# A change to a kernel

A Trainium2 kernel in Tile. Each change is traced through the code before it is run; then its result is given, and at the end why.

## The inputs

From the reference program:

~~~python
D_MODEL = 1024
BATCH = 1
SEQ = 512
DEPTH = 1
CHUNK = 64
HEAD_DIM = 64
N_HEADS_A = 8
N_HEADS_B = 8
WIDTH_A = N_HEADS_A * HEAD_DIM
WIDTH_B = N_HEADS_B * HEAD_DIM
LEFT_CHUNKS = 8
BAND = (LEFT_CHUNKS + 1) * CHUNK
MAX_REL = 128
N_REL = 2 * MAX_REL + 1
SB_BLOCK = 128
N_EXPERTS = 16
N_GROUPS = 4
EXPERTS_PER_GROUP = N_EXPERTS // N_GROUPS
TOP_K = 2
D_EXPERT = 512
ALPHA = (2 * DEPTH) ** 0.25
BETA_INIT = (8 * DEPTH) ** -0.25
LN_EPS = 1e-5
SPLIT_A = 3 * WIDTH_A
SPLIT_B = SPLIT_A + 3 * WIDTH_B
PROJ_COLS = SPLIT_B + 2 * D_MODEL
kernel_name = "hybrid_chunked_relpos_stickbreaking_grouped_moe_deepnorm"
_drawn_inputs = setup_inputs
def setup_inputs(seed: int = 0) -> dict:
    key = jax.random.key(seed)
    ks = jax.random.split(key, 16)
    f32 = jnp.float32
    col_scale = np.ones((PROJ_COLS,), np.float32)
    col_scale[2 * WIDTH_A:3 * WIDTH_A] = BETA_INIT
    col_scale[SPLIT_A + 2 * WIDTH_B:SPLIT_B] = BETA_INIT
    x = jax.random.normal(ks[0], (BATCH, SEQ, D_MODEL), f32)
    w_in = jax.random.normal(ks[1], (DEPTH, D_MODEL, PROJ_COLS), f32) * D_MODEL ** -0.5 * jnp.asarray(col_scale)
    rel_bias = jax.random.normal(ks[2], (DEPTH, N_HEADS_A, N_REL), f32) * 0.1
    w_up_a = jax.random.normal(ks[3], (DEPTH, WIDTH_A, D_MODEL), f32) * WIDTH_A ** -0.5 * BETA_INIT
    w_up_b = jax.random.normal(ks[4], (DEPTH, WIDTH_B, D_MODEL), f32) * WIDTH_B ** -0.5 * BETA_INIT
    w_out = jax.random.normal(ks[5], (DEPTH, D_MODEL, D_MODEL), f32) * D_MODEL ** -0.5 * BETA_INIT
    ln1_g = 1.0 + 0.02 * jax.random.normal(ks[6], (DEPTH, D_MODEL), f32)
    ln1_b = 0.02 * jax.random.normal(ks[7], (DEPTH, D_MODEL), f32)
    w_router = jax.random.normal(ks[8], (D_MODEL, N_EXPERTS), f32) * D_MODEL ** -0.5
    b_router = 0.01 * jax.random.normal(ks[9], (N_EXPERTS,), f32)
    w_gate = jax.random.normal(ks[10], (DEPTH, N_EXPERTS, D_MODEL, D_EXPERT), f32) * D_MODEL ** -0.5 * BETA_INIT
    w_up = jax.random.normal(ks[11], (DEPTH, N_EXPERTS, D_MODEL, D_EXPERT), f32) * D_MODEL ** -0.5 * BETA_INIT
    w_down = jax.random.normal(ks[12], (DEPTH, N_EXPERTS, D_EXPERT, D_MODEL), f32) * D_EXPERT ** -0.5 * BETA_INIT
    ln2_g = 1.0 + 0.02 * jax.random.normal(ks[13], (DEPTH, D_MODEL), f32)
    ln2_b = 0.02 * jax.random.normal(ks[14], (DEPTH, D_MODEL), f32)
    return {"x": x, "w_in": w_in, "rel_bias": rel_bias, "w_up_a": w_up_a, "w_up_b": w_up_b,
            "w_out": w_out, "ln1_g": ln1_g, "ln1_b": ln1_b, "w_router": w_router,
            "b_router": b_router, "w_gate": w_gate, "w_up": w_up, "w_down": w_down,
            "ln2_g": ln2_g, "ln2_b": ln2_b}
def setup_inputs(seed=0):
    import zlib
    import numpy as np
    out = dict(_drawn_inputs(seed))
    spreads = {}
    factors = {'rel_bias': 8.0, 'w_up_a': 4.006, 'b_router': 16.346, 'ln2_g': 7.529, 'ln2_b': 7.885}
    for name, (base, spread) in spreads.items():
        noise = np.random.default_rng([zlib.crc32(name.encode()), seed]).standard_normal(out[name].shape)
        drawn = base * np.exp(spread * noise) if base else spread * noise
        out[name] = __import__('jax').numpy.asarray(drawn.astype(out[name].dtype))
    for name, factor in factors.items():
        out[name] = (out[name] * factor).astype(out[name].dtype)
    return out
~~~

## The kernel

This version passes the check below. Parts that the changes do not touch are left out, as marked.

~~~python
from contextlib import ExitStack
import concourse.bass as bass
import concourse.tile as tile
from concourse import mybir
from concourse._compat import with_exitstack
F32 = mybir.dt.float32
F32R = mybir.dt.float32r
BF = mybir.dt.bfloat16
I32 = mybir.dt.int32
AF = mybir.ActivationFunctionType
OP = mybir.AluOpType
AX = mybir.AxisListType
P = 128
S = 512
D = 1024
KT = D // P
NT = S // P
HD = 64
NE = 16
DE = 512
CAP = 128
ALPHA = 2.0 ** 0.25
EPS = 1e-5
SCALE = HD ** -0.5
NEG = -1.0e30
BIG = 16384
TINY = 2.0 ** -126
NG = 8
NRAW = 23
NRAW3 = 11
AHEAD = 4
GATHERS = ((2, 1),), ((2, 1),), (), ((1, 0), (2, 1))
RAW1 = 2
EARLY = 2
RING = 4
NXG = 2
LASTP = 180
WARM = 8
WARM2 = 8
WARM3 = 4
WARM4 = 2
NWO1 = 2
@with_exitstack
def kernel_body(ctx: ExitStack, tc: tile.TileContext, xT, x, wq, wv, relr, wupa, wupb, wout,
                      ln1g, ln1b, wrt, brt, gbc, wg, wu, wd, ln2g, ln2b, out):
    nc = tc.nc
    PSUM = bass.MemoryType.PSUM
    def sb(name, bufs=1, side="left"):
        return tc.tile_pool(name=name, bufs=bufs, side=side, reuse_waits="tile")
    def ps(name):
        return tc.tile_pool(name=name, bufs=1, space=PSUM, reuse_waits="tile")
    const = ctx.enter_context(sb("const"))
    ring = ctx.enter_context(sb("ring"))
    dram = ctx.enter_context(tc.tile_pool(name="dram", bufs=1, space=bass.MemoryType.DRAM))
    ctx.enter_context(nc.allow_non_contiguous_dma(reason="row layouts"))
    x1d = dram.tile([S, D], F32, name="x1d")
    x1k = dram.tile([S, D], F32, name="x1k")
    jp = const.tile([P, P], I32, name="jp")
    nc.gpsimd.iota(jp, pattern=[[1, P]], base=0, channel_multiplier=-1)
    ident = const.tile([P, P], F32, name="ident")
    nc.vector.tensor_scalar(ident, jp, 0.0, None, op0=OP.is_equal)
    identb = const.tile([P, P], BF, name="identb")
    nc.vector.tensor_scalar(identb, jp, 0.0, None, op0=OP.is_equal)
    sbmask = const.tile([P, P], BF, name="sbmask")
    nc.vector.tensor_scalar(sbmask, jp, 0.0, NEG, op0=OP.is_ge, op1=OP.mult)
    tri = const.tile([P, P], BF, name="tri")
    nc.vector.tensor_scalar(tri, jp, 0.0, None, op0=OP.is_gt)
    mhalf = const.tile([P, 1], F32, name="mhalf")
    nc.gpsimd.memset(mhalf, -0.5)
    ones = const.tile([P, P], BF, name="ones")
    nc.gpsimd.memset(ones, 1.0)
    onesf = const.tile([P, P], F32, name="onesf")
    nc.gpsimd.memset(onesf, 1.0)
    slots = const.tile([P, P], F32, name="slots")
    nc.gpsimd.iota(slots, pattern=[[1, P]], base=1, channel_multiplier=0,
                   allow_small_or_imprecise_dtypes=True)
    off4 = const.tile([P, NT], F32, name="off4")
    nc.gpsimd.iota(off4, pattern=[[-P, NT]], base=1, channel_multiplier=0,
                   allow_small_or_imprecise_dtypes=True)
    c4 = const.tile([P, 4], F32, name="c4")
    nc.gpsimd.iota(c4, pattern=[[-1, 4]], base=4, channel_multiplier=0, allow_small_or_imprecise_dtypes=True)
    tie = const.tile([P, 4, 4], F32, name="tie")
    nc.gpsimd.iota(tie, pattern=[[-1, 4], [1, 4]], base=0, channel_multiplier=0, allow_small_or_imprecise_dtypes=True)
    nc.vector.tensor_scalar(tie, tie, 0.0, -TINY, op0=OP.is_lt, op1=OP.mult)
    tokf = const.tile([P, NT, NE], F32, name="tokf")
    nc.gpsimd.iota(tokf, pattern=[[P, NT], [0, NE]], base=BIG, channel_multiplier=1,
                   allow_small_or_imprecise_dtypes=True)
    part = const.tile([P, 1], BF, name="part")
    nc.gpsimd.iota(part, pattern=[[0, 1]], base=0, channel_multiplier=1, allow_small_or_imprecise_dtypes=True)
    aux = const.tile([P, NT], BF, name="aux")
    nc.gpsimd.iota(aux, pattern=[[P, NT]], base=-BIG, channel_multiplier=0,
                   allow_small_or_imprecise_dtypes=True)
    ordered, pe_order = [False], [False]
    def ko(ins):
        pe = pe_order[0] and ins.ins.engine == mybir.EngineType.PE
        return tc.keep_in_program_order(ins) if ordered[0] or pe else ins
    def split_hi(raw, eng="a"):
        hi = ring.tile([P, 1024], F32R, name="whi", bufs=RING)
        lo = ring.tile([P, 1024], F32R, name="wlo", bufs=RING)
        if eng == "a":
            ko(nc.scalar.activation(hi, raw, AF.Copy))
        else:
            ko(nc.vector.tensor_copy(hi, raw))
        return raw, hi, lo
    def split_lo(raw, hi, lo, eng="v"):
        e = nc.vector if eng == "v" else nc.gpsimd
        ko(e.tensor_tensor(lo, raw, hi.bitcast(F32), op=OP.subtract))
        return hi, lo
    def split(raw, eng="a", leng="v"):
        return split_lo(*split_hi(raw, eng), leng)
    def split_w(src):
        raw = raw1.tile([P, 1024], F32, name="raw", bufs=RAW1)
        nc.sync.dma_start(raw, src)
        return split(raw)
    def busy(o, n):
        for _ in range(n):
            ko(nc.tensor.matmul(o.rearrange("p (k f) -> p k f", k=4), ones, ones[:, None, :].to_broadcast([P, 4, P]),
                                start=True, stop=True))
    def mm3(o, ahi, alo, bhi, blo, start, stop):
        ko(nc.tensor.matmul(o, ahi, bhi, start=start, stop=False))
        ko(nc.tensor.matmul(o, ahi, blo, start=False, stop=False))
        ko(nc.tensor.matmul(o, alo, bhi, start=False, stop=stop))
    e_r1 = ExitStack()
    raw1 = e_r1.enter_context(sb("raw1", side="right"))
    e_o = ExitStack()
    opool = e_o.enter_context(sb("o", side="right"))
    e_x = ExitStack()
    xpool = e_x.enter_context(sb("xt", side="right"))
    e_g = ExitStack()
    gpool = e_g.enter_context(sb("gates", side="right"))
    e_at = ExitStack()
    at = e_at.enter_context(sb("at", side="right"))
    aps = e_at.enter_context(ps("aps"))
    xhi = xpool.tile([P, KT, S], F32R, name="xhi")
    xlo = xpool.tile([P, KT, S], F32R, name="xlo")
    VT = []
    OH = [opool.tile([P, 4, S], F32R, name=f"ohi{b}") for b in range(2)]
    OL = [opool.tile([P, 4, S], F32R, name=f"olo{b}") for b in range(2)]
    def load_x(c, first):
        raw = at.tile([P, 1024], F32, name="xr", bufs=2)
        if c == 0:
            w = raw1.tile([P, 1024], F32, name="raw", bufs=RAW1)
            hi = ring.tile([P, 1024], F32R, name="whi", bufs=RING)
            lo = ring.tile([P, 1024], F32R, name="wlo", bufs=RING)
            parts = [slice(0, 512), slice(512, 1024)]
        else:
            parts = [slice(0, 1024)]
        for k, cs in enumerate(parts):
            n = 2 // len(parts)
            nc.sync.dma_start(raw[:, cs].rearrange("p (k t) -> p k t", k=n),
                              xT[(2 * c + k) * P:(2 * c + k + n) * P].rearrange("(k p) t -> p k t", p=P))
            if c == 0:
                nc.scalar.dma_start(w[:, cs], first[:, cs])
        for k in range(2):
            cs = slice(k * 512, (k + 1) * 512)
            nc.scalar.activation(xhi[:, 2 * c + k], raw[:, cs], AF.Copy)
            nc.vector.tensor_tensor(xlo[:, 2 * c + k], raw[:, cs], xhi[:, 2 * c + k].bitcast(F32), op=OP.subtract)
            if c == 0:
                nc.scalar.activation(hi[:, cs], w[:, cs], AF.Copy)
                nc.vector.tensor_tensor(lo[:, cs], w[:, cs], hi[:, cs].bitcast(F32), op=OP.subtract)
        return (hi, lo) if c == 0 else None
    def values(b):
        VT.append(at.tile([P, NT, 512], F32, name=f"v{b}"))
        acc = [aps.tile([P, 512], F32, name="s" if i < 2 else "tp", bufs=2) for i in range(NT)]
        for c in range(4):
            w = load_x(c, wv[b, c]) if b == 0 else None
            hi, lo = w or split_w(wv[b, c])
            for k in range(2):
                for i in range(NT):
                    kt = 2 * c + k
                    ts = slice(i * P, (i + 1) * P)
                    mm3(acc[i], xhi[:, kt, ts], xlo[:, kt, ts], hi[:, k * 512:(k + 1) * 512],
                        lo[:, k * 512:(k + 1) * 512], kt == 0, kt == KT - 1)
        for i in range(NT):
            nc.scalar.activation(VT[b][:, i], acc[i], AF.Copy)
    def project(col, done, psum=None):
        st = {}
        def step(kt):
            if kt == 0:
                st["w"] = split_w(wq[col])
                st["o"] = psum() if psum else aps.tile([P, S], F32, name="pj", bufs=3)
            hi, lo = st["w"]
            cs = slice(kt * P, (kt + 1) * P)
            mm3(st["o"], hi[:, cs], lo[:, cs], xhi[:, kt], xlo[:, kt], kt == 0, kt == KT - 1)
            if kt == KT - 1:
                done(st["o"])
        return [lambda kt=kt: step(kt) for kt in range(KT)]
    def qk_proj(b, pr):
        heads = [[], []]
        sgn = -SCALE if b == 0 else SCALE
        def q_done(pq):
            for h in range(2):
                hs = slice(h * HD, (h + 1) * HD)
                q = at.tile([P, S], F32R, name="q", bufs=4)
                nc.scalar.activation(q[0:HD], pq[hs], AF.Copy, scale=sgn)
                nc.vector.scalar_tensor_tensor(q[HD:P], pq[hs], sgn, q[0:HD].bitcast(F32),
                                               op0=OP.mult, op1=OP.subtract)
                heads[h].append(q)
        def k_done(pk):
            for h in range(2):
                hs = slice(h * HD, (h + 1) * HD)
                k1 = at.tile([P, S], F32R, name="k1", bufs=4)
                k2 = at.tile([P, S], F32R, name="k2", bufs=4)
                for z in range(2):
                    nc.scalar.activation(k1[z * HD:(z + 1) * HD], pk[hs], AF.Copy)
                for z in range(2):
                    nc.vector.tensor_tensor(k2[z * HD:(z + 1) * HD], pk[hs], k1[0:HD].bitcast(F32),
                                            op=OP.subtract)
                heads[h] += [k1, k2]
        return project(12 * b + pr, q_done), project(12 * b + 4 + pr, k_done), heads
    def scores(hd, i, mask):
        q, k1, k2 = hd
        n = (i + 1) * P
        nn = max(n, 256)
        s = aps.tile([P, S], F32, name="s", bufs=2)
        qs = q[:, i * P:(i + 1) * P]
        ko(nc.tensor.matmul(s[:, :nn], qs, k1[:, :nn], start=True, stop=False))
        ko(nc.tensor.matmul(s[:, :nn], qs, k2[:, :nn], start=False, stop=not mask))
        if mask:
            ko(nc.tensor.matmul(s[:, n - P:n], identb, sbmask, start=False, stop=True))
        return s
    class Head:
        def __init__(self, b, pr, h, hd):
            self.b, self.h, self.head, self.hd = b, h, 2 * pr + h, hd
            self.p, self.off = [], 0
        def S(self, i):
            (self.softmax if self.b == 0 else self.sticks)(i)
        def softmax(self, i):
            if i == 0:
                self.tb = at.tile([P, S], F32, name="bt", bufs=2)
                nc.sync.dma_start(self.tb, relr[self.head])
                nc.gpsimd.tensor_scalar(self.tb, self.tb, -1.0, 1.0, op0=OP.mult, op1=OP.mult)
                nc.gpsimd.memset(self.tb[0:HD, S - HD:S], -NEG)
                self.st = at.tile([P, 3, NT], F32, name="st", bufs=2)
# ... lines 235 to 237 left out
            l = at.tile([P, S], F32, name="l", bufs=2)
            nc.vector.tensor_tensor_reduce(l[:, :n], s[:, :n], self.tb[:, S - n:], scale=1.0, scalar=-NEG,
                                           op0=OP.add, op1=OP.min, accum_out=st[:, 0, i:i + 1])
            p = at.tile([P, S], F32, name="p", bufs=6)
# ... lines 242 to 246 left out
        def sticks(self, i):
            n = (i + 1) * P
            s = scores(self.hd, i, True)
            kp = at.tile([P, S], F32, name="l", bufs=2)
            nc.scalar.activation(kp[:, :n], s[:, :n], AF.Sigmoid, scale=-1.0)
            bt = at.tile([P, S], F32, name="bt", bufs=2)
            nc.scalar.activation(bt[:, :n], s[:, :n], AF.Sigmoid)
            g = at.tile([P, S], F32, name="g", bufs=2)
            nc.vector.tensor_tensor_scan(g[:, :n][:, ::-1], kp[:, :n][:, ::-1], kp[:, :n][:, ::-1],
                                         1.0, op0=OP.mult, op1=OP.bypass)
            p = at.tile([P, S], F32, name="p", bufs=6)
# ... lines 258 to 260 left out
        def T(self, u):
            if u == 0:
                self.pT = at.tile([P, 1280], F32, name="pT", bufs=2)
            tp = aps.tile([P, S], F32, name="tp", bufs=2)
# ... lines 265 to 274 left out
        def V(self, pv):
            hs = slice(self.h * HD, (self.h + 1) * HD)
            cs = slice(self.head * HD, (self.head + 1) * HD)
            off = 0
            for j in range(NT):
                n = S - j * P
                ko(nc.tensor.matmul(pv[hs, j * P:], VT[self.b][:, j, cs], self.pT[:, off:off + n],
                                    start=j == 0, stop=j == NT - 1))
                off += n
    logits = []
    def gate(c, b, g, psum=None):
        def done(pg):
            if phase[0]:
                nc.scalar.activation(g, pg, AF.Sigmoid)
            else:
                nc.scalar.activation(g, pg, AF.Copy)
                logits.append(g)
        return project(24 + 8 * b + c, done, psum)
    early, queue, phase = {}, [], [0]
    for n in range(NG):
        c, b = divmod(n, 2)
        early[c, b] = gpool.tile([P, S], F32, name=f"ge{n}")
        queue += gate(c, b, early[c, b])
    def run(steps, n=KT):
        for f in steps[:n]:
            f()
        del steps[:n]
    pe_order[0] = True
    pairs = [(b, pr) for b in range(2) for pr in range(4)]
    busy(aps.tile([P, S], F32, name="pv", bufs=1), WARM)
# ... lines 305 to 310 left out
    def products(k):
        b, pr = pairs[k // 2]
        if k % 2 == 0:
            pvs.append(aps.tile([P, S], F32, name="pv", bufs=1))
        heads_[k].V(pvs[-1])
        if k % 2:
            nc.scalar.activation(OH[b][:, pr], pvs[-1], AF.Copy)
            nc.vector.tensor_tensor(OL[b][:, pr], pvs[-1], OH[b][:, pr].bitcast(F32), op=OP.subtract)
    pvs = []
    for k in range(2 * len(pairs)):
# ... lines 321 to 325 left out
        H = Head(b, pr, k % 2, heads[k % 2])
        if k % 2 == 0:
            nxt = None
            if k // 2 + 1 < len(pairs):
                Q, K, nxt = qk_proj(*pairs[k // 2 + 1])
                F = [Q, K]
            else:
                F = [queue, queue]
# ... lines 334 to 375 left out
    xn = [raw3.tile([P, D], F32, name=f"raw{NRAW + 8 + i}") for i in range(NT - 1)]
    xn.append(x1p.tile([P, D], F32, name="xn"))
    lnw = x1p.tile([P, 2, D], F32, name="lnw")
    nc.scalar.dma_start(lnw[:, 0], ln1g.to_broadcast([P, D]))
    nc.scalar.dma_start(lnw[:, 1], ln1b.to_broadcast([P, D]))
    wr = mp.tile([P, KT, NE], F32, name="wr")
    nc.scalar.dma_start(wr, wrt.rearrange("(k p) e -> p k e", p=P))
    gb = mp.tile([P, 2, KT], F32, name="gb")
    nc.scalar.dma_start(gb, gbc)
    br = mp.tile([1, NE], F32, name="br")
    nc.scalar.dma_start(br, brt)
    wrb = mp.tile([P, KT, NE], F32, name="wrb")
# ... lines 388 to 391 left out
    MH, ML = ([raw3.tile([P, KT, P], F32R, name=f"raw{NRAW + 2 * i + n}") for i in range(NT)] for n in range(2))
    rsum = mp.tile([P, 2, NE], F32, name="rsum")
# ... lines 394 to 396 left out
    pgb = mps.tile([P, 2, NE], F32, name="tx")
    nc.tensor.matmul(pgb, onesf, rsum, start=True, stop=True)
    gbw = mp.tile([P, 2, NE], F32, name="gbw")
    nc.vector.tensor_copy(gbw, pgb)
    wo = []
    for c2 in range(KT // 2):
        gates = {}
        for c in (2 * c2, 2 * c2 + 1):
            for b in range(2):
                if (c, b) in early:
                    g = early[c, b]
                else:
                    g = mp.tile([P, S], F32, name=f"g{b}", bufs=2)
                    run(gate(c, b, g, lambda: mps.tile([P, S], F32, name="a", bufs=3)))
                gates[c, b] = g
        for b, wup in enumerate((wupa, wupb)):
            hi, lo = split_w(wup[c2])
            for c in (2 * c2, 2 * c2 + 1):
                g = gates[c, b]
                pu = mps.tile([P, S], F32, name="a", bufs=3)
# ... lines 417 to 434 left out
    xgb = [keep.tile([P, D], F32, name=f"xg{j}") for j in range(NXG)]
    loaded, nbig = [], [0]
    nwo = 8 - NWO1
    rota = [*range(nwo, NRAW), *range(nwo)]
    rota += [NRAW + n for n in (0, 1, 2, 3, 8, 4, 5, 6, 9, 7, 10)]
    def slot(n):
        return n if n < nwo else rota[(n - nwo) % len(rota)]
    def place(n, dt=F32):
        return (rawp if n < NRAW else raw3).tile([P, 1024], dt, name=f"raw{n}")
    def big(dt=F32):
        n = slot(nbig[0])
        nbig[0] += 1
        return place(n, dt)
    def load2(src):
        raw = big()
        nc.sync.dma_start(raw, src)
        return raw
# ... lines 452 to 461 left out
    def prefetch(hold=False, queue=nc.sync):
        n = len(loaded)
        if n < len(stream):
            raw = big() if n >= NXG else xgb[n]
            if hold:
                ko(nc.gpsimd.memset(raw[0:1, 0:1], 0.0))
            o = raw if len(stream[n].shape) == 2 else raw.rearrange("p (k f) -> p k f", k=2)
            ko(queue.dma_start(o, stream[n]))
            loaded.append(raw)
    used = []
    def next_w(hi=False, low=None):
        n = len(used)
        k = n % 12
        if hi:
            used.append(n)
            return split_hi(loaded[n])
        pool = n < LASTP and k in (1, 4, 9)
        r = split(loaded[n], "v" if k == 3 and n > 8 else "a", low or ("g" if pool else "v"))
        used.append(n)
        if n >= 4:
            prefetch()
        return r
    po = [mps.tile([P, 512], F32, name="o", bufs=4) for _ in range(NT)]
# ... lines 485 to 492 left out
    stt = [mp.tile([P, 2, 6], F32, name=f"lnst{i}") for i in range(NT)]
    def residual(i, hf, po):
        hs = slice(hf * 512, (hf + 1) * 512)
        ko(nc.vector.scalar_tensor_tensor(xn[i][:, hs], xn[i][:, hs], ALPHA, po, op0=OP.mult, op1=OP.add))
        ko(nc.vector.bn_stats(stt[i][:, hf], xn[i][:, hs]))
    for i in range(NT):
        residual(i, 0, po[i])
    wo = [split(r) for r in wo_raw[4 - NWO1:]]
    for _ in range(NRAW + NXG):
        prefetch()
    def small(name, dt=F32):
        return mp.tile([P, NT, NE], dt, name=name)
    lofs = small("lofs")
    lg = keep.tile([P, NT, NE], F32, name="lg")
    mb = keep.tile([P, NT, NE], BF, name="mb")
    pos = keep.tile([P, NT, NE], F32, name="pos")
    vmax = keep.tile([P, NT], F32, name="vmax")
    rs = keep.tile([P, NT], F32, name="rs")
    idx = keep.tile([P, NE], I32, name="idx")
    lp = mps.tile([P, 2, NT, NE], F32, name="tx")
    mvs = []
    def bc(t, n):
        return t[:, :, None].to_broadcast([P, NT, n])
    xts = {}
    def router_t(i, hf):
        tp = mps.tile([P, 512], F32, name="a", bufs=3)
        for k in range(4):
            kt = 4 * hf + k
            ko(nc.tensor.transpose(tp[:, k * P:(k + 1) * P], xn[i][:, kt * P:(kt + 1) * P], ident))
        xt = xts[i, hf] = mp.tile([P, 512], F32, name=f"g{hf}", bufs=2)
        if hf and i == NT - 1:
            for cs in (slice(0, 256), slice(256, 512)):
                ko(nc.scalar.activation(xt[:, cs], tp[:, cs], AF.Copy))
        else:
            ko(nc.scalar.activation(xt, tp, AF.Copy))
    def router_m(i, hf):
        for k in range(4):
            ko(nc.tensor.matmul(lp[:, hf, i], xts[i, hf][:, k * P:(k + 1) * P], wr[:, 4 * hf + k],
                                start=k == 0, stop=k == 3))
    def norm_stats(i):
        mv = mp.tile([P, 4], F32, name="lnmv", bufs=4)
        mvs.append(mv)
        ko(nc.vector.bn_aggr(mv[:, 0:2], stt[i].rearrange("p a b -> p (a b)")))
        ko(nc.vector.tensor_scalar(mv[:, 1:2], mv[:, 1:2], EPS, None, op0=OP.add))
        ko(nc.gpsimd.tensor_tensor(rs[:, i:i + 1], mv[:, 1:2], mhalf, op=OP.pow))
    def offset_mean(i):
        ko(nc.vector.scalar_tensor_tensor(lofs[:, i], gbw[:, 0], mvs[i][:, 0:1], lp[:, 0, i],
                                          op0=OP.mult, op1=OP.subtract))
    def offsets(i):
        mv = mvs[i]
        ko(nc.vector.tensor_tensor(mv[:, 2:3], mv[:, 1:2], rs[:, i:i + 1], op=OP.mult))
        ko(nc.vector.scalar_tensor_tensor(lofs[:, i], gbw[:, 1], mv[:, 2:3], lofs[:, i],
                                          op0=OP.mult, op1=OP.subtract))
    x1s = xn
    def norm(i):
        mv = mvs[i]
        ko(nc.vector.scalar_tensor_tensor(mv[:, 3:4], mv[:, 0:1], -1.0, rs[:, i:i + 1], op0=OP.mult, op1=OP.mult))
        ko(nc.scalar.activation(xn[i], xn[i], AF.Identity, bias=mv[:, 3:4], scale=rs[:, i:i + 1]))
        for k, op in enumerate((OP.mult, OP.add)):
            for hs in (h0, h1):
                ko(nc.gpsimd.tensor_tensor(xn[i][:, hs], xn[i][:, hs], lnw[:, k, hs], op=op))
    def store(d, i, hs=slice(0, D)):
        ko(nc.sync.dma_start(d[i * P:(i + 1) * P, hs], x1s[i][:, hs]))
    pp = mps.tile([P, NT, NE], F32, name="o", bufs=4)
    def route(i):
# ... lines 558 to 560 left out
        gm, en, og, d, c, rk = (mp.tile([P] + sh, F32, name=n) for n, sh in (
            ("gm", [4]), ("en", [4]), ("og", [4]), ("d", [4, 4, 4]), ("c", [4, 4, 4]), ("rk", [4, 4])))
        kk = mp.tile([P, 1], F32, name="kk")
# ... lines 564 to 573 left out
    def positions(i):
        ko(nc.tensor.matmul(pp[:, i], tri, mb[:, i], start=True, stop=i == 0))
        for j in range(i):
            ko(nc.tensor.matmul(pp[:, i], ones, mb[:, j], start=False, stop=j == i - 1))
        ko(nc.vector.scalar_tensor_tensor(pos[:, i], pp[:, i], 1.0, mb[:, i], op0=OP.add, op1=OP.mult))
    def slot_onehot(e, oh=None, a=0, b=NT):
        if oh is None:
            oh = (ep if e % 3 == 2 else keep).tile([P, NT, P], BF, name=f"oh{e % 3}")
        ko(nc.vector.tensor_tensor(oh[:, a:b], slots[:, None, :].to_broadcast([P, b - a, P]),
                                   pos[:, a:b, e:e + 1].to_broadcast([P, b - a, P]), op=OP.is_equal))
        return oh
    def slot_rows(e, oh, pi):
        for i in range(NT):
            ko(nc.tensor.matmul(pi, oh[:, i], part, start=i == 0, stop=False))
            ko(nc.tensor.matmul(pi, oh[:, i], aux[:, i:i + 1], start=False, stop=i == NT - 1))
    def slot_tables(a, b, ohs, psum, tag):
        n = 3 if ohs else 5
        pi = psum.tile([P, b - a, n], F32, **tag)
        for e in range(a, b):
            oh = ohs[e] if ohs else lateoh.pop(e)
            for i in range(NT):
                ko(nc.tensor.matmul(pi[:, e - a], oh[:, i], wp[:, i, e, :n], start=i == 0, stop=i == NT - 1))
        if not ohs:
            rows = keep.tile([P, b - a, 1], F32, name="rows")
            ko(nc.vector.tensor_reduce(rows, pi[:, :, 3:5], axis=AX.X, op=OP.add))
            ko(nc.vector.tensor_scalar(idx[:, a:b], rows[:, :, 0], float(BIG), None, op0=OP.add))
        ko(nc.vector.tensor_reduce(wsl[:, a:b], pi[:, :, 0:3], axis=AX.X, op=OP.add))
    lateoh = {}
    p2 = {}
    def out_proj(i, a, b):
        ts = slice(i * P, (i + 1) * P)
        if a == 0:
            p2[i] = mps.tile([P, 512], F32, name="o", bufs=4)
        for kt in range(a, b):
            hi, lo = wo[kt // 2]
            ws = slice((kt % 2) * 512, (kt % 2 + 1) * 512)
            mm3(p2[i], MH[i][:, kt], ML[i][:, kt], hi[:, ws], lo[:, ws], kt == 0, kt == KT - 1)
        if b == KT:
            residual(i, 1, p2[i])
    ordered[0] = True
    h0, h1 = slice(0, 512), slice(512, D)
    for i in range(NT):
# ... lines 616 to 644 left out
        if i == 2:
            ohs = [slot_onehot(e, None, 0, 2) for e in range(2)]
        if i < NT - 1:
            for n in range(EARLY + (i == 1)):
# ... lines 649 to 659 left out
    for e in range(2):
        slot_onehot(e, ohs[e], 2, 3)
    ko(nc.vector.scalar_tensor_tensor(x1s[3][:, h0], x1s[3][:, h0], rs[:, 3:4], lnw[:, 1, h0], op0=OP.mult, op1=OP.add))
    ko(nc.scalar.activation(x1s[3][:, h1], x1s[3][:, h1], AF.Copy, scale=rs[:, 3:4]))
# ... lines 664 to 669 left out
    def gather(e):
        ko(nc.gpsimd.indirect_dma_start(
            out=xgb[e % NXG], out_offset=None, in_=x1d,
            in_offset=bass.IndirectOffsetOnAxis(ap=idx[:, e:e + 1], axis=0),
            bounds_check=S - 1, oob_is_err=False))
    pis = []
    for e in range(2):
        slot_onehot(e, ohs[e], 3, 4)
        pis.append(mps.tile([P, 1], F32, name="o", bufs=4))
        slot_rows(e, ohs[e], pis[e])
    for e in range(2):
        ko(nc.vector.tensor_scalar(idx[:, e:e + 1], pis[e], float(BIG), None, op0=OP.add))
    busy(mps.tile([P, 512], F32, name="a", bufs=3), WARM2)
# ... lines 683 to 687 left out
    pr = keep.tile([P, NT, NE], F32, name="pr")
    ko(nc.vector.tensor_tensor(pr, lg, bc(vmax, NE), op=OP.subtract))
    ko(nc.vector.tensor_tensor(pr, pr, bc(rs, NE), op=OP.mult))
    ko(nc.scalar.activation(pr, pr, AF.Exp))
    pc = mps.tile([P, NE], F32, name="o", bufs=4)
    for i in range(NT):
        ko(nc.tensor.matmul(pc, ones, mb[:, i], start=i == 0, stop=i == NT - 1))
    ci = keep.tile([P, 1], I32, name="ci")
    cm = mp.tile([P, 1], F32, name="cm")
# ... lines 697 to 699 left out
    ep = ctx.enter_context(sb("ep"))
    eps_ = ctx.enter_context(ps("eps"))
    for n in range(NRAW3 - NT * EARLY):
        prefetch()
# ... lines 704 to 708 left out
    wet = keep.tile([P, NE, NT], F32, name="wet")
    wp = keep.tile([P, NT, NE, 5], BF, name="wp")
    nc.gpsimd.tensor_copy(wp[:, :, :, 3], part[:, None, :].to_broadcast([P, NT, NE]))
    nc.gpsimd.tensor_copy(wp[:, :, :, 4], bc(aux, NE))
    wsl = keep.tile([P, NE], F32, name="wsl")
    def token_weights():
        sm = ep.tile([P, NT, 1], F32, name="sm")
        rest = wet.rearrange("p e t -> p t e")
        for k, out in enumerate((pr, rest)):
            ko(nc.vector.tensor_reduce(sm, pr, axis=AX.X, op=OP.add))
            ko(nc.vector.reciprocal(sm, sm))
            ko(nc.vector.scalar_tensor_tensor(out, pr, (1.0, 1.0 / ALPHA)[k], sm.to_broadcast([P, NT, NE]),
                                              op0=OP.mult, op1=OP.mult))
            if k == 0:
                ko(nc.vector.tensor_tensor(pr, pr, mb, op=OP.mult))
        for k in range(3):
            ko(nc.vector.tensor_copy(wp[:, :, :, k], rest))
            if k < 2:
                new = ep.tile([P, NT, NE], F32, name=f"rest{k}")
                ko(nc.vector.tensor_tensor(new, rest, wp[:, :, :, k], op=OP.subtract))
                rest = new
    xgt = {}
    def transpose_x(e, hf):
        gh, gl = xgt[e, hf] = [ep.tile([P, 4, P], F32R, name=n, bufs=3) for n in ("gh", "gl")]
        xg = xgb[e % NXG]
        tp = eps_.tile([P, 512], F32, name="tx")
        for k in range(4):
            kt = 4 * hf + k
            ko(nc.tensor.transpose(tp[:, k * P:(k + 1) * P], xg[:, kt * P:(kt + 1) * P], ident))
        t3_ = tp.rearrange("p (k t) -> p k t", k=4)
        ko(nc.scalar.activation(gh, t3_, AF.Copy))
        ko(nc.vector.tensor_tensor(gl, t3_, gh.bitcast(F32), op=OP.subtract))
    def weights():
        return pre.pop(0)[-2:]
    def ahead(**kw):
        if len(used) < len(stream) and len(pre) < RING - 1:
            pre.append(next_w(**kw))
    yhl = []
    def split_y(py, hf, part):
        ws = slice(hf * 512, (hf + 1) * 512)
        if part == 0:
            ko(nc.scalar.activation(yhl[0][:, ws], py[hf], AF.Copy))
            return
        ko(nc.vector.tensor_tensor(yhl[1][:, ws], py[hf], yhl[0][:, ws].bitcast(F32), op=OP.subtract))
    def down(e, hh, hl):
        py = [eps_.tile([P, 512], F32, name=f"py{j}") for j in range(2)]
        def mm(c, hf, hi, lo):
            ws = slice(hf * 512, (hf + 1) * 512)
            mm3(py[hf], hh[:, c], hl[:, c], hi[:, ws], lo[:, ws], c == 0, c == 3)
        if e == NE - 1:
            w4 = []
            for hf in range(2):
                for c in range(4):
                    if hf == 0:
                        w = pre.pop(0)
                        if c > 1:
                            split_lo(*w)
                        w4.append(w[-2:])
                    mm(c, hf, *w4[c])
                    if hf == 0:
                        ahead(hi=True)
                if hf == 0:
                    yhl.extend(big(F32R) for _ in range(2))
                    for part in range(2):
                        split_y(py, 0, part)
            return py
        for c in range(4):
            if e + 2 < NE and c in (0, 2):
                transpose_x(e + 2, c // 2)
            hi, lo = weights()
            for hf in range(2):
                mm(c, hf, hi, lo)
            ahead()
        y = ep.tile([P, D], F32, name="y")
        for hf in range(2):
            ko(nc.scalar.activation(y[:, hf * 512:(hf + 1) * 512], py[hf], AF.Copy))
        ko(nc.gpsimd.indirect_dma_start(
            out=x1d, out_offset=bass.IndirectOffsetOnAxis(ap=idx[:, e:e + 1], axis=0),
            in_=y, in_offset=None, bounds_check=S - 1, oob_is_err=False, compute_op=OP.add))
    def general():
        names = [slot(nbig[0] + n) for n in range(6)]
        nbig[0] += 6
        def at_(n, shape=None):
            t = place(names[n])
            return t if shape is None else t[:, :shape[0] * shape[1]].rearrange("p (k t) -> p k t", k=shape[0])
        with tc.If(cnt > CAP):
            ov = ep.tile([P, NT, NE], F32, name="ov")
            nc.vector.tensor_scalar(ov, pos, float(CAP), -float(BIG), op0=OP.is_gt, op1=OP.mult)
            nc.vector.tensor_tensor(ov, ov, tokf, op=OP.add)
            oi = ep.tile([P, NE, NT], I32, name="oi")
            nc.vector.tensor_copy(oi.rearrange("p e t -> p t e"), ov)
            oid = dram.tile([P, NE, NT], I32, name="oid")
            nc.gpsimd.dma_start(oid, oi)
            wed = dram.tile([P, NE, NT], F32, name="wed")
            nc.gpsimd.dma_start(wed, wet)
            with tc.For_i(0, NE, 1) as ei:
                oe = ep.tile([P, 1, NT], I32, name="oe")
                nc.gpsimd.dma_start(oe, oid[:, bass.ds(ei, 1)])
                we = ep.tile([P, 1, NT], F32, name="we")
                nc.gpsimd.dma_start(we, wed[:, bass.ds(ei, 1)])
                for i in range(NT):
                    xi = at_(0)
                    nc.gpsimd.dma_start(xi, x1k[i * P:(i + 1) * P])
                    gx = at_(1, (KT, P))
                    for hf in range(2):
                        tp = eps_.tile([P, 512], F32, name="tx")
                        for k in range(4):
                            kt = 4 * hf + k
                            nc.tensor.transpose(tp[:, k * P:(k + 1) * P], xi[:, kt * P:(kt + 1) * P], ident)
                        nc.vector.tensor_copy(gx[:, 4 * hf:4 * hf + 4], tp.rearrange("p (k t) -> p k t", k=4))
                    gu = [eps_.tile([P, DE], F32, name=f"py{j}") for j in range(2)]
                    for w, src in enumerate((wg, wu)):
                        for c in range(4):
                            wt = at_(2 + c % 2, (2, DE))
                            nc.gpsimd.dma_start(wt, src[bass.ds(ei, 1), 2 * c * P:(2 * c + 2) * P].rearrange(
                                "o (k p) f -> p (o k) f", p=P))
                            for k in range(2):
                                kt = 2 * c + k
                                nc.tensor.matmul(gu[w], gx[:, kt], wt[:, k], start=kt == 0, stop=kt == KT - 1)
                    hg = at_(4)[:, :DE]
                    nc.scalar.activation(hg, gu[0], AF.Silu)
                    nc.vector.tensor_tensor(hg, hg, gu[1], op=OP.mult)
                    tp = eps_.tile([P, 512], F32, name="tx")
                    for k in range(4):
                        nc.tensor.transpose(tp[:, k * P:(k + 1) * P], hg[:, k * P:(k + 1) * P], ident)
                    ht = at_(1, (4, P))
                    nc.vector.tensor_copy(ht, tp.rearrange("p (k t) -> p k t", k=4))
                    y = at_(5)
                    for hf in range(2):
                        yp = eps_.tile([P, 512], F32, name="th")
                        for c in range(2):
                            wt = at_(2 + c % 2, (2, 512))
                            nc.gpsimd.dma_start(wt, wd[bass.ds(ei, 1), 2 * c * P:(2 * c + 2) * P,
                                                       hf * 512:(hf + 1) * 512].rearrange(
                                                           "o (k p) f -> p (o k) f", p=P))
                            for k in range(2):
                                nc.tensor.matmul(yp, ht[:, 2 * c + k], wt[:, k],
                                                 start=c + k == 0, stop=c + k == 2)
                        nc.scalar.activation(y[:, hf * 512:(hf + 1) * 512], yp, AF.Copy,
                                             scale=we[:, 0, i:i + 1])
                    nc.gpsimd.indirect_dma_start(
                        out=x1d, out_offset=bass.IndirectOffsetOnAxis(ap=oe[:, 0, i:i + 1], axis=0),
                        in_=y, in_offset=None, bounds_check=S - 1, oob_is_err=False,
                        compute_op=OP.add)
    def hidden_last():
        hh = ep.tile([P, 4, P], F32R, name="hh")
        hl = ep.tile([P, 4, P], F32R, name="hl")
        tps = []
        for z in range(2):
            hs = slice(z * 256, (z + 1) * 256)
            ko(nc.vector.scalar_tensor_tensor(h[:, hs], pgu[1][:, hs], wsl[:, NE - 1:], h[:, hs],
                                              op0=OP.mult, op1=OP.mult))
            tps.append(eps_.tile([P, 2, P], F32, name=("th", "tx")[z]))
            for k in range(2):
                ko(nc.tensor.transpose(tps[z][:, k], h[:, hs][:, k * P:(k + 1) * P], ident))
            ko(nc.scalar.activation(hh[:, 2 * z:2 * z + 2], tps[z], AF.Copy))
        split_lo(*pre[1])
        for z in range(2):
            ks = slice(2 * z, 2 * z + 2)
            ko(nc.vector.tensor_tensor(hl[:, ks], tps[z], hh[:, ks].bitcast(F32), op=OP.subtract))
        return hh, hl
    def hidden_t(h):
        tp = eps_.tile([P, 512], F32, name="th")
        for k in range(4):
            ko(nc.tensor.transpose(tp[:, k * P:(k + 1) * P], h[:, k * P:(k + 1) * P], ident))
        hh = ep.tile([P, 4, P], F32R, name="hh")
        hl = ep.tile([P, 4, P], F32R, name="hl")
        t3_ = tp.rearrange("p (k t) -> p k t", k=4)
        ko(nc.scalar.activation(hh, t3_, AF.Copy))
        ko(nc.vector.tensor_tensor(hl, t3_, hh.bitcast(F32), op=OP.subtract))
        return hh, hl
    lnw2, base = [], []
    def final_select():
        sel = big(F32R)[:, :S]
        gid = ep.tile([P, NT + 1], F32, name="gid")
        ko(nc.vector.tensor_copy(gid[:, NT:], idx[:, NE - 1:]))
        ko(nc.vector.tensor_scalar(gid[:, :NT], off4, gid[:, NT:], None, op0=OP.add))
        for i in range(NT):
            ko(nc.vector.tensor_scalar(sel[:, i * P:(i + 1) * P], slots, gid[:, i:i + 1], None, op0=OP.is_equal))
        return sel
    def final_loads():
        for i in range(NT):
            base.append(big())
            nc.sync.dma_start(base[i], x1d[i * P:(i + 1) * P])
        lnw2.extend(big() for _ in range(2))
    transpose_x(0, 0)
    for e in range(NE):
        pgu = [eps_.tile([P, DE], F32, name=n, bufs=2) for n in ("pg", "pu")]
        for c in range(8):
            if c == 2 and e:
                hid = hidden_t(h)
            if e == 0 and c in (2, 4, 6):
                transpose_x(c // 4, c // 2 % 2 if c < 4 else c // 2 % 2)
            if c == AHEAD and e:
                down(e - 1, *hid)
            late = e + 3 < NE
            if e == 0 and c == 1:
                token_weights()
            if e == 0 and c == 3:
                slot_tables(0, 2, ohs, eps_, dict(name="th"))
                for n in (2, 3):
                    lateoh[n] = slot_onehot(n)
            if e == 0 and c == 5:
                slot_tables(2, 4, {}, eps_, dict(name="th"))
            if c == 6 and late and e:
                slot_tables(e + 3, e + 4, {}, eps_, dict(name="th"))
            hi, lo = weights()
            gh, gl = xgt[e, c // 4]
            for k in range(2):
                kt = c // 2 * 2 + k
                ws = slice(k * 512, (k + 1) * 512)
                mm3(pgu[c % 2], gh[:, kt % 4], gl[:, kt % 4], hi[:, ws], lo[:, ws], kt == 0, kt == KT - 1)
            last = e == NE - 1
            if c == (6 if last else 7):
                h = ep.tile([P, DE], F32, name="h")
                ko(nc.scalar.activation(h, pgu[0], AF.Silu))
            if c == 7 and not last:
                ko(nc.vector.scalar_tensor_tensor(h, pgu[1], wsl[:, e:e + 1], h, op0=OP.mult, op1=OP.mult))
            ahead(hi=last and c > 5)
            if e == NE - 1 and c == 1:
                sel = final_select()
            if c == 3 and e and late:
                lateoh[e + 3] = slot_onehot(e + 3)
            for n in GATHERS[e % 4]:
                if c == (n[1] if e else 5) and e + n[0] < NE:
                    gather(e + n[0])
            if last and c == 5:
                ordered[0] = False
                general()
                ordered[0] = True
                final_loads()
    busy(eps_.tile([P, 512], F32, name="py1"), WARM3)
    hid = hidden_last()
    busy(eps_.tile([P, 512], F32, name="py1"), WARM4)
    py = down(NE - 1, *hid)
    pf, xos = {}, []
    mvs = [ep.tile([P, 8], F32, name="mv", bufs=4) for _ in range(NT)]
    sqs = [big() for _ in range(2)]
    def combine(i, hf):
        ws = slice(hf * 512, (hf + 1) * 512)
        if hf == 0:
            pf[i, hf] = eps_.tile([P, 512], F32, name=("pg", "pu")[i % 2], bufs=2)
        else:
            pf[i, hf] = eps_.tile([P, 512], F32, name=("th", "tx", "py0", "py1")[i])
        for n in range(2):
            ko(nc.tensor.matmul(pf[i, hf], sel[:, i * P:(i + 1) * P], yhl[n][:, ws], start=n == 0, stop=n == 1))
    def norm_add(i, hf):
        ws = slice(hf * 512, (hf + 1) * 512)
        mv = mvs[i]
        ko(nc.vector.tensor_tensor_reduce(base[i][:, ws], pf[i, hf], base[i][:, ws], scale=1.0, scalar=0.0,
                                          op0=OP.add, op1=OP.add, accum_out=mv[:, hf:hf + 1]))
        if hf == 0:
            ko(nc.gpsimd.tensor_scalar(mv[:, 5:6], mv[:, 0:1], -2.0 / D, 1.0, op0=OP.mult, op1=OP.mult))
    def norm_mean(i):
        mv = mvs[i]
        ko(nc.gpsimd.tensor_scalar(mv[:, 2:3], mv[:, 0:1], mv[:, 1:2], -1.0 / D, op0=OP.add, op1=OP.mult))
    def norm_square(i, hf):
        mv = mvs[i]
        ws = slice(hf * 512, (hf + 1) * 512)
        ko(nc.scalar.activation(sqs[i % 2][:, ws], base[i][:, ws], AF.Square, bias=mv[:, 5:6],
                                accum_out=mv[:, 3 + hf:4 + hf]))
        if hf == 1:
            ko(nc.scalar.activation(mv[:, 6:7], mv[:, 5:6], AF.Square, bias=mv[:, 2:3], scale=-1.0))
    def norm_gain(i):
        xos.append(big())
        ko(nc.vector.scalar_tensor_tensor(xos[i], base[i], mvs[i][:, 2:3], lnw2[0], op0=OP.add, op1=OP.mult))
    def norm_dev(i):
        mv = mvs[i]
        ko(nc.gpsimd.tensor_scalar(mv[:, 3:4], mv[:, 3:4], mv[:, 4:5], 1.0 / D, op0=OP.add, op1=OP.mult))
        ko(nc.gpsimd.tensor_scalar(mv[:, 3:4], mv[:, 3:4], mv[:, 6:7], EPS / ALPHA ** 2, op0=OP.subtract, op1=OP.add))
        ko(nc.gpsimd.tensor_tensor(mv[:, 7:8], mv[:, 3:4], mhalf, op=OP.pow))
    def norm_out(i, hf, eng):
        xo = xos[i]
        ws = slice(hf * 512, (hf + 1) * 512)
        rstd = mvs[i][:, 7:8]
        if eng == "g":
            ko(nc.scalar.activation(xo[:, ws], xo[:, ws], AF.Copy, scale=rstd))
            ko(nc.gpsimd.tensor_tensor(xo[:, ws], xo[:, ws], lnw2[1][:, ws], op=OP.add))
        else:
            ko(nc.vector.scalar_tensor_tensor(xo[:, ws], xo[:, ws], rstd, lnw2[1][:, ws], op0=OP.mult, op1=OP.add))
        ko((nc.scalar if i == 1 else nc.sync).dma_start(out[i * P:(i + 1) * P, ws], xo[:, ws]))
    for src, t in zip((ln2g, ln2b), lnw2):
        ko(nc.vector.memset(t[0:1, 0:1], 0.0))
        nc.sync.dma_start(t, src.to_broadcast([P, D]))
    for i in range(NT):
        combine(i, 0)
    split_y(py, 1, 0)
    norm_add(0, 0)
    split_y(py, 1, 1)
    for i in range(NT):
        combine(i, 1)
    norm_square(0, 0)
    norm_add(1, 0)
    norm_square(1, 0)
    norm_add(2, 0)
    norm_add(0, 1)
    norm_mean(0)
    norm_square(0, 1)
    norm_add(3, 0)
    norm_add(1, 1)
    norm_mean(1)
    norm_dev(0)
    norm_square(1, 1)
    norm_gain(0)
    norm_dev(1)
    norm_add(2, 1)
    norm_mean(2)
    norm_out(0, 0, "g")
    norm_square(2, 0)
    norm_gain(1)
    norm_square(2, 1)
    norm_add(3, 1)
    norm_mean(3)
    norm_dev(2)
    norm_out(0, 1, "g")
    norm_square(3, 0)
    norm_square(3, 1)
    norm_out(1, 1, "v")
    norm_gain(2)
    norm_gain(3)
    norm_dev(3)
    norm_out(1, 0, "g")
    for i in (2, 3):
        for hf in range(2):
            norm_out(i, hf, "v")
def kernel(x, w_in, rel_bias, w_up_a, w_up_b, w_out, ln1_g, ln1_b, w_router, b_router,
           w_gate, w_up, w_down, ln2_g, ln2_b):
    import numpy as np
    import concourse.bacc as bacc
    from concourse.bass_utils import run_bass_kernel_spmd
    c = np.ascontiguousarray
    x2 = x[0]
    w = w_in[0]
    wq = c(w.reshape(KT, P, 40, P).transpose(2, 1, 0, 3)).reshape(40, P, 1024)
    wv = np.stack([w[:, 1024:1536], w[:, 2560:3072]])
    wv = c(wv.reshape(2, 4, 2, P, 512).transpose(0, 1, 3, 2, 4)).reshape(2, 4, P, 1024)
    rel = np.clip(384 + np.arange(P)[:, None] - np.arange(S)[None, :], -128, 128) + 128
    relr = c(rel_bias[0][:, rel])
    def up(a):
        return c(a[0].reshape(4, P, 4, 256).transpose(2, 1, 0, 3)).reshape(4, P, 1024)
    wo = c(w_out[0].reshape(4, 2, P, 2, 512).transpose(3, 0, 2, 1, 4)).reshape(2, 4, P, 1024)
    host = {
        "xT": c(x2.T), "x": c(x2), "wq": wq, "wv": wv, "relr": relr, "wupa": up(w_up_a),
        "wupb": up(w_up_b), "wout": wo, "ln1g": c(ln1_g), "ln1b": c(ln1_b), "wrt": c(w_router),
        "brt": c(b_router.reshape(1, NE)),
        "gbc": c(np.stack([ln1_g.reshape(KT, P).T, ln1_b.reshape(KT, P).T], axis=1)), "wg": c(w_gate[0]), "wu": c(w_up[0]), "wd": c(w_down[0]),
        "ln2g": c(ln2_g), "ln2b": c(ln2_b),
    }
    nc = bacc.Bacc("TRN2", target_bir_lowering=False, num_devices=1)
    arrays, args = {}, []
    for name, a in host.items():
        arrays[f"in_{name}_dram"] = a
        args.append(nc.dram_tensor(f"in_{name}_dram", a.shape, mybir.dt.from_np(a.dtype),
                                   kind="ExternalInput").ap())
    args.append(nc.dram_tensor("out_0_dram", (S, D), F32, kind="ExternalOutput").ap())
    with tile.TileContext(nc, schedule_with_timeline_sim=True) as tc:
        kernel_body(tc, *args)
    r = run_bass_kernel_spmd(nc, [arrays], core_ids=[0])
    return r.results[0]["out_0_dram"].reshape(1, S, D)
~~~

## The check

Each version is built for the chip and then run in the instruction-level simulator with its race detector on. The run must end, and the outputs must be finite and agree with the reference within bounds. A version can fail by a data race, a semaphore race, a deadlock, NaN or inf, wrong values, a read of memory that it has not written, or a refusal by the build. The simulator fills memory that was never written with NaN and refuses most reads of bytes that still belong to an earlier tile. Tile gives a tile its slot at its first write; tiles of one tag take their slots in the order in which the code first writes them, while other ready work may be reordered; a deadlock over slots is found when the kernel is built.

## Change 1, to the kernel above

~~~diff
--- before.py
+++ after.py
@@ -26,14 +26,14 @@
 BIG = 16384
 TINY = 2.0 ** -126
 NG = 8
-NRAW = 23
+NRAW = 22
 NRAW3 = 11
 AHEAD = 4
-GATHERS = ((2, 1),), ((2, 1),), (), ((1, 0), (2, 1))
+GATHERS = ((3, 0),), (), ((2, 3), (3, 3)), ((3, 0),)
 RAW1 = 2
 EARLY = 2
 RING = 4
-NXG = 2
+NXG = 3
 LASTP = 180
 WARM = 8
 WARM2 = 8
@@ -929,8 +929,8 @@
                 sel = final_select()
             if c == 3 and e and late:
                 lateoh[e + 3] = slot_onehot(e + 3)
-            for n in GATHERS[e % 4]:
-                if c == (n[1] if e else 5) and e + n[0] < NE:
+            for n in GATHERS[e % 4] if e else ((2, 5), (3, 6)):
+                if c == n[1] and e + n[0] < NE:
                     gather(e + n[0])
             if last and c == 5:
                 ordered[0] = False
~~~

### Trace

1. The diff in order.
   - `NRAW` 23 to 22: one fewer `raw{n}` tag in `rawp`; the `raw3` names `NRAW + ...` and `rota` shift.
   - `GATHERS`: new (distance, c) pairs per `e % 4`.
   - `NXG` 2 to 3: one more [128, 1024] F32 `xg{j}` tile in `keep`; `xgb[e % NXG]` changes modulus.
   - The gather loop: `e == 0` uses `((2, 5), (3, 6))`, otherwise the table with `c == n[1]`.

2. Space and slot counts. One 4 KiB row leaves `rawp` and one enters `keep`, so the growth nets to nothing in the printed lines. `nwo` is 6. `rota` is 6..21, 0..5, then eleven `raw3` numbers: length 33. The loop `range(NRAW + NXG)` still makes 25 prefetches: three into `xgb`, 22 through `big()`. If `wo_raw` consumed `nbig` 0..5 (its creation is left out), those 22 take slots 6..21 and 0..5, exactly `rawp`. The next `big()` is `raw22`, which is `NRAW + 0`, in `raw3`. The names of `xn` and `MH`/`ML` use the same base, so the shift is consistent.

3. Does stream 2, now in `xgb[2]`, get overwritten before its split? `gather(2)` comes at e=0, c=5. The first product at c=0 takes one entry of `pre` and each c takes another in stream order, so stream 2 has been split by c=2. Its read precedes the gather in program order on a tracked tile. Closed.

4. Is each slot free at its gather? `transpose_x(e + 2)` stands in `down(e)`, called from iteration e+1 at c=4.
   - `gather(3)`, e=0 c=6, slot 0: `transpose_x(0)` is traced before the loop and at c=2.
   - `gather(4)`, e=2 c=3, slot 1: `transpose_x(1)` is at e=0, c=4 and 6.
   - `gather(5)`, e=2 c=3, slot 2: `transpose_x(2)` is in `down(0)` at e=1.
   - `gather(6)`, e=3 c=0, slot 0: `transpose_x(3)` is in `down(1)` at e=2.
   - `gather(7)`, e=4 c=0, slot 1: `transpose_x(4)` is in `down(2)` at e=3.
   - Last, `gather(15)`, e=12 c=0, slot 0: `transpose_x(12)` is in `down(10)` at e=11.
   No live rows are overwritten.

5. Is every expert gathered once, before its transpose? e%4==2 yields e+2 and e+3, e%4==3 yields e+3, and e%4==0 yields e+3; thus 4, 5, 6, 7 come from e=2, 2, 3, 4, and so on to 12, 13, 14, 15 from e=10, 10, 11, 12. Experts 2 and 3 come from e=0. `transpose_x(4)` at e=3 follows `gather(4)` at e=2. All are covered.

6. Could a gather from `x1d` see an accumulated row of its own group? The first scatter of experts 4..7 is in `down(4)` at e=5 c=4, after `gather(7)` at e=4. Likewise `gather(3)` at e=0 precedes `down(0)`. Group order holds as before, though `route` is partly left out.

7. Who writes `idx[:, e:e + 1]` before each gather reads it? For 0 and 1, the `tensor_scalar(idx[:, e:e + 1], pis[e], ...)` loop. For 2 and 3, `slot_tables(2, 4, ...)` at e=0 c=5, which stands above the gather loop in the same trip. Both early gathers are covered.

8. For later experts the printed writer is `if c == 6 and late and e: slot_tables(e + 3, e + 4, ...)`, through `idx[:, a:b]`.
   - idx 4: e=1 c=6. `gather(4)` at e=2 c=3 follows it.
   - idx 5: e=2 c=6. `gather(5)` is at e=2 c=3, three trips earlier.
   - idx 6: e=3 c=6, while `gather(6)` is at e=3 c=0.
   - idx 7: e=4 c=6, while `gather(7)` is at e=4 c=0.
   The old table issued `gather(5)` at e=3 c=1, after the e=2 write. At c=3 of e=2 even the one-hot for expert 5 has only just been traced by `lateoh[e + 3] = slot_onehot(e + 3)`.

9. Can scheduling rescue it? A dependency goes from an earlier write in code order to a later read; here the write comes later, so Tile would hold it behind the gather as a write after a read. `ko` also pins each in the program order of its own engine. `idx` is a `keep` tile already holding columns 0..4, so it has its slot; column 5 keeps its unwritten fill. No printed line clears `idx`. `bounds_check` with `oob_is_err=False` governs the offset values, not the read of unwritten offset bytes.

10. Weighing. Space, slots, coverage and scatter order hold. The certain fault is `gather(5)` at e=2 c=3 reading `idx[:, 5:6]` before `slot_tables(5, 6)` writes it; experts 6 and 7 repeat it, as does each later group. Wrong rows or NaN in `xgb[2]` would be consequences. The forecast is a refused read of never-written memory at `gather(5)`.

Verdict before the run: it reads memory that it has not written, or goes out of bounds (chance of passing: 3 in 100).

### Result

The version read memory that it had not written, or went out of bounds.

~~~text
RuntimeError: Attempt to read data for sbuf tensor idx_3309 (id: 543) accessed memory that's potentially conflicting with
  - xr_218 (line 140, id: 44)
~~~

## Trying a fix

Steps 8 and 9 found this fault. The message's tensor `idx_3309` is the `idx` they discuss; `xr_218` (line 140) is the earlier tile whose bytes the unwritten columns still cover. The new `GATHERS` entries (2, 3), (3, 3) and (3, 0) set it off.

~~~diff
--- before.py
+++ after.py
@@ -30,5 +30,5 @@
 NRAW3 = 11
 AHEAD = 4
-GATHERS = ((3, 0),), (), ((2, 3), (3, 3)), ((3, 0),)
+GATHERS = ((3, 6),), ((3, 6),), ((3, 6),), ((3, 6),)
 RAW1 = 2
 EARLY = 2
~~~

Each gather from expert 4 on now follows `slot_tables(e + 3, e + 4, ...)` in the same c=6 trip. Slot `e % NXG` was released by `transpose_x(e)` in the previous iteration, and `gather(7)` at e=4 precedes `down(4)` at e=5. The gather of expert 4 now follows only the scatter of expert 0, which rests on disjoint groups, as the old table did. Left-out lines and the shifted row rotation remain the risk, judged small. Chance of passing: 85 in 100.

The patched version passed the check.

The pass confirms that gathering after the column's write removes the refused read; the patched version was not run on a chip. The patch cures the fault, and keeps `NXG = 3` and the `e == 0` pair. It gives up only the part of the move that came before the write: `gather(5)`, `gather(6)` and `gather(7)` now stand at c=6 of e=2, 3 and 4, still before their old places at c=1 of e=3, 4 and 5, and `gather(4)` stands at e=1, c=6, before both its old place and the one in change 1. That expert 4's rows are untouched by the scatter of expert 0 rests on `route`, which is partly left out. The cause wrongly blames "(2, 3)": that issues `gather(4)` at e=2, after idx 4's write at e=1, c=6.

## Why change 1 failed

An indirect gather must follow, in code order, the write of its own offset column; Tile turns a write placed later into a write after a read, so it cannot save the gather. The rule comes from the code's order, the refusal from the message, which names `idx` but no column; that column 5 is the first one read too early comes from the code's order as well. In the passing kernel `gather(5)` came at e=3, c=1, after the write at e=2, c=6.

A chip would be harmed (not run): the offsets would be leftover bits, `bounds_check` only limits which are used, and `xgb[2]` would not receive expert 5's rows.

The trace in hindsight. The verdict before the run was right. Step 8 decided it; its counts for experts 5, 6 and 7 hold. Step 9 is false in "column 5 keeps its unwritten fill", and step 10 repeats it with "never-written memory": those bytes still belonged to an earlier tile. The outcome is unaffected. Step 9 is right that scheduling cannot rescue the read. Step 2 rested on the left-out creation of `wo_raw`, step 3 on the left-out filling of `pre` and `stream`, and step 6 partly on `route`. The failing run does not test step 6. The patched version passed with `NXG = 3` and the `e == 0` pair, but with other gather times from expert 4 on, so it does not test the changed table itself.

To carry over. When a change issues an indirect gather earlier, compare, for every expert in a period of the table, the trip that writes its offset column with the trip that gathers. Freeing the destination buffer does not make the offsets ready.
